# A change to a kernel

A Trainium2 kernel in raw Bass. Each change is traced through the code before it is run; then its result is given, and at the end why.

## The inputs

From the reference program:

~~~python
D_MODEL = 1024
BATCH = 1
SEQ = 512
DEPTH = 2
SWA_Q_HEADS = 8
SWA_KV_HEADS = 2
SWA_HEAD_DIM = 64
WINDOW = 128
ROT_DIM = SWA_HEAD_DIM // 4
ROPE_THETA = 500000.0
GDN_HEADS = 4
GDN_HEAD_DIM = 128
CONV_K = 4
GDN_CHUNK = 64
RET_HEADS = 4
RET_QK_DIM = 256
RET_V_DIM = 512
RET_CHUNK = 128
XPOS_THETA = 10000.0
N_GROUPS = 4
EXPERTS_PER_GROUP = 8
N_EXPERTS = N_GROUPS * EXPERTS_PER_GROUP
TOP_K = 2
D_EXPERT = 512
MOE_BLOCK = 128
EPS = 1e-6
SWA_Q_W = SWA_Q_HEADS * SWA_HEAD_DIM
SWA_KV_W = SWA_KV_HEADS * SWA_HEAD_DIM
GDN_W = GDN_HEADS * GDN_HEAD_DIM
EVEN_SPLITS = (SWA_Q_W, SWA_KV_W, SWA_KV_W, 3 * GDN_W, GDN_W, GDN_HEADS, GDN_HEADS)
EVEN_IN = SWA_Q_W + 2 * SWA_KV_W + 4 * GDN_W + 2 * GDN_HEADS
EVEN_MIX = SWA_Q_W + GDN_W
RET_QK_W = RET_HEADS * RET_QK_DIM
RET_V_W = RET_HEADS * RET_V_DIM
ODD_SPLITS = (RET_QK_W, RET_QK_W, RET_V_W, RET_V_W)
ODD_IN = 2 * RET_QK_W + 2 * RET_V_W
ODD_MIX = RET_V_W
kernel_name = 'hybrid_swa_gdn_retention_hmoe'
def setup_inputs(seed: int = 0) -> dict:
    key = jax.random.key(seed)
    ks = jax.random.split(key, 24)
    f32 = jnp.float32
    n_even = (DEPTH + 1) // 2
    n_odd = DEPTH // 2
    def normal(k, shape, scale):
        return jax.random.normal(k, shape, f32) * scale
    def gain(k, shape):
        return 1.0 + 0.02 * jax.random.normal(k, shape, f32)
    dt = jnp.exp(jax.random.uniform(ks[5], (n_even, GDN_HEADS), f32, np.log(1e-3), np.log(1e-1)))
    return {
        'x': normal(ks[0], (BATCH, SEQ, D_MODEL), 1.0),
        'ln_mix_even': gain(ks[1], (n_even, D_MODEL)),
        'w_in_even': normal(ks[2], (n_even, D_MODEL, EVEN_IN), D_MODEL ** -0.5),
        'conv_w_even': normal(ks[3], (n_even, CONV_K, 3 * GDN_W), CONV_K ** -0.5),
        'a_log_even': jnp.log(jax.random.uniform(ks[4], (n_even, GDN_HEADS), f32, 1.0, 16.0)),
        'dt_bias_even': dt + jnp.log(-jnp.expm1(-dt)),
        'q_gain_even': gain(ks[6], (n_even, SWA_HEAD_DIM)),
        'k_gain_even': gain(ks[7], (n_even, SWA_HEAD_DIM)),
        'sinks_even': normal(ks[8], (n_even, SWA_Q_HEADS), 1.0),
        'gdn_gain_even': gain(ks[9], (n_even, GDN_HEAD_DIM)),
        'w_out_even': normal(ks[10], (n_even, EVEN_MIX, D_MODEL), EVEN_MIX ** -0.5),
        'ln_mix_odd': gain(ks[11], (n_odd, D_MODEL)),
        'w_in_odd': normal(ks[12], (n_odd, D_MODEL, ODD_IN), D_MODEL ** -0.5),
        'w_out_odd': normal(ks[13], (n_odd, ODD_MIX, D_MODEL), ODD_MIX ** -0.5),
        'ln_ffn': gain(ks[14], (DEPTH, D_MODEL)),
        'w_router_group': normal(ks[15], (DEPTH, D_MODEL, N_GROUPS), D_MODEL ** -0.5),
        'b_router_group': normal(ks[16], (DEPTH, N_GROUPS), 0.01),
        'w_router_expert': normal(ks[17], (DEPTH, D_MODEL, N_EXPERTS), D_MODEL ** -0.5),
        'b_router_expert': normal(ks[18], (DEPTH, N_EXPERTS), 0.01),
        'w_gate': normal(ks[19], (DEPTH, N_EXPERTS, D_MODEL, D_EXPERT), D_MODEL ** -0.5),
        'w_up': normal(ks[20], (DEPTH, N_EXPERTS, D_MODEL, D_EXPERT), D_MODEL ** -0.5),
        'w_down': normal(ks[21], (DEPTH, N_EXPERTS, D_EXPERT, D_MODEL), D_EXPERT ** -0.5),
    }
def setup_inputs(seed=0):
    import zlib
    import numpy as np
    out = dict(_drawn_inputs(seed))
    spreads = {}
    factors = {'k_gain_even': 2.751}
    for name, (base, spread) in spreads.items():
        noise = np.random.default_rng([zlib.crc32(name.encode()), seed]).standard_normal(out[name].shape)
        drawn = base * np.exp(spread * noise) if base else spread * noise
        out[name] = jnp.asarray(drawn.astype(out[name].dtype))
    for name, factor in factors.items():
        out[name] = (out[name] * factor).astype(out[name].dtype)
    return out
~~~

## The kernel

This version passes the check below. Parts that the changes do not touch are left out, as marked.

~~~python
from contextlib import ExitStack
import numpy as np
import concourse.bass as bass
from concourse import mybir
F32 = mybir.dt.float32
F32R = mybir.dt.float32r
I32 = mybir.dt.int32
ALU = mybir.AluOpType
ACT = mybir.ActivationFunctionType
AX = mybir.AxisListType.X
P = 128
D = 1024
SEQ = 512
NT = SEQ // P
KT = D // P
# ... lines 16 to 18 left out
SLOT = 4096
# ... lines 20 to 24 left out
RH, RQ, RV = 4, 256, 512
NG, EPG, NE, DE = 4, 8, 32, 512
SLOTS = 64
NR = NG + NE
# ... lines 29 to 47 left out
    half = ADH // 8
# ... lines 49 to 64 left out
def columns(tables):
    at, n = {}, 0
    for name, a in tables.items():
        at[name] = (n, n + a.shape[1])
        n += a.shape[1]
    return at, n
def program(nc, x, ln_mix_even, w_in_even, conv_w_even, a_log_even, dt_bias_even, q_gain_even, k_gain_even,
            sinks_even, gdn_gain_even, w_out_even, ln_mix_odd, w_in_odd, w_out_odd, ln_ffn,
            w_router_group, b_router_group, w_router_expert, b_router_expert, w_gate, w_up, w_down,
            const_even, const_odd, out, upto=4):
# ... lines 75 to 81 stand in the diff
            return ctx.enter_context(nc.sbuf_tensor(name, shape, dt))
        def sem(name):
            return ctx.enter_context(nc.semaphore(name))
        def sb_twin(name, shape):
            at = -(-nc.sbuf_base // 32) * 32
# ... lines 87 to 89 left out
        X = sb("X", [P, NT, D])
        XN, XN_r = sb_twin("XN", [P, NT, D])
        HT, HT_r = sb_twin("HT", [P, KT, SEQ])
        CE = sb("CE", [P, n_even])
        gainB = sb("gainB", [P, D])
        sumsq = sb("sumsq", [P, NT])
        rstd = sb("rstd", [P, NT])
# ... lines 97 to 102 stand in the diff
        PARAMS = 16 * 7
        PB = [ctx.enter_context(nc.psum_tensor(f"bank{i}", [P, 512], F32)) for i in range(8)]
        def const(name):
            a, b = ce[name]
            return CE[:, a:b]
        ident, ones = const("ident"), const("ones")
        HTU = ring_r[:, 1, :].rearrange("p (k n) -> p k n", k=KT)
        HTU0 = ring_r[:, 4, :].rearrange("p (k n) -> p k n", k=KT)
        WU0 = ring_r[:, 5, :]
        WU = [ring_r[:, 5, :], ring_r[:, 0, :]]
        def split_mm(pe, out, lhs, rhs, first, last):
            for i, (a, b) in enumerate(((0, 0), (0, 1), (1, 0))):
                mm = pe.matmul(out, lhs[a], rhs[b], start=(first and i == 0), stop=(last and i == 2))
            return mm
# ... lines 117 to 170 left out
        for i in range(NE // 2):
            chunks += [[None]] * 6
# ... lines 173 to 180 stand in the diff
        ss_done, rstd_done, xn_done, tr_done, tr_out_a, tr_out_d = (sem(s) for s in (
            "ss_done", "rstd_done", "xn_done", "tr_done", "tr_out_a", "tr_out_d"))
        act_step, dve_step, pool_step = sem("act_step"), sem("dve_step"), sem("pool_step")
        S = {}
        def sg(name):
            if name not in S:
                S[name] = sem(name)
            return S[name]
        class Steps:
            def __init__(self, eng, s):
                self.eng, self.sem, self.n = eng, s, 0
            def __call__(self, ins):
                ins.then_inc(self.sem, 1)
                self.n += 1
            def wait(self):
                self.eng.wait_ge(self.sem, self.n)
            def then(self, ins):
                self(ins)
                self.wait()
        def alone(eng):
            eng.sem_inc(turns, 1)
        R_EVEN, R_MOE0, R_ODD, R_MOE1 = 8, 12, 12 + 32, 12 + 32 + 4
        TR_OUT = (0, 8, 12, 20, 24)
        def x_wait(eng, ph, t):
            if ph == 0:
                eng.wait_ge(x_in if t < 2 else sg("x_in_late"), 16)
# ... lines 207 to 283 stand in the diff
        qk_gain, sink_b, alog_b, dtb_b, gdn_gain = prm[:, 0:640], prm[:, 640:648], prm[:, 648:652], prm[:, 652:656], prm[:, 656:784]
        smalls = s_(400)
# ... lines 286 to 293 left out
        mixed = s_.n
# ... lines 295 to 314 left out
        def split_kvq_act(act, i):
            c, up, a = kvq_part(i)
            act.wait_ge(w_landed[c], landed(c))
            act.copy(up[:, a], slot_of(c)[:, a]).then_inc(sg("e_upper"), 1)
        def split_kvq_pool(pool):
            for i in range(6):
                c, up, a = kvq_part(i)
                pool.wait_ge(sg("e_upper"), i + 1)
                pool.tensor_tensor(ring_r[:, c, a], slot_of(c)[:, a], up[:, a].bitcast(F32), ALU.subtract).then_inc(sg("e_lower"), 1)
        def gdn_part(a, n):
            return a.rearrange("p (k s n) -> p k s n", k=KT, s=4)[:, :, n % 4, :]
        def split_gdn_act(act, n):
# ... lines 327 to 335 left out
            act.copy(gdn_part(WU0, n), gdn_part(slot_of(c), n)).then_inc(sg("e_upper"), 1)
        def split_gdn_pool(pool, n):
            c = gdn_at[n // 4]
            pool.wait_ge(sg("e_upper"), E_GDN + n + 1)
            pool.tensor_tensor(gdn_part(ring_r[:, c % RING, :], n), gdn_part(slot_of(c), n), gdn_part(WU0, n).bitcast(F32), ALU.subtract).then_inc(sg("e_lower"), 1)
# ... lines 341 to 816 left out
        def gdn_dve(dve, step):
# ... lines 818 to 826 left out
            for pair in pairs:
# ... lines 828 to 850 left out
                for h in pair:
# ... lines 852 to 854 left out
                    def products(b, rest):
                        kk = H.bank[b][:, :].rearrange("p (t s n) -> p t s n", t=2, s=2)
# ... lines 857 to 869 left out
                for h in pair:
                    H = heads[h % 2]
                    dve.wait_ge(sg("d_T"), nth(h, 0, LEVELS))
                    dve.tensor_tensor(H.Tc, bc("diag", HB), H.Cc, ALU.subtract).then_inc(sg("d_Tm"), 1)
# ... lines 874 to 879 left out
                for lv in range(LEVELS):
# ... lines 881 to 887 left out
                    for h in pair:
# ... lines 889 to 896 left out
                        elif lv == LEVELS - 2:
                            step.then(dve.tensor_tensor(H.TTm[lo, :, lo], H.TTc[lo], b[lo], ALU.subtract))
                            dve.tensor_tensor(H.TTm[hi, :, hi], H.TTc[hi], b[hi], ALU.subtract).then_inc(sg("d_T"), 1)
                        else:
                            dve.tensor_tensor(H.TTc, H.TTc if lv else bc("diag", HB), b, ALU.subtract).then_inc(sg("d_T"), 1)
                    for h in pair if 0 < lv < LEVELS - 1 else ():
# ... lines 903 to 905 left out
                        dve.tensor_tensor(H.Tc, H.Tc, sq4(H.bank[2]), ALU.subtract).then_inc(sg("d_Tm"), 1)
                for h in pair:
                    dve.memset(heads[h % 2].St, 0.0).then_inc(sg("d_S"), 1)
                for n in range(NT):
                    for h in pair:
# ... lines 911 to 913 left out
                        dve.scalar_tensor_tensor(H.St, H.St, H.eGB[:, n, P - 1:P], H.bank[2][:, 0:GD], ALU.mult, ALU.add).then_inc(sg("d_S"), 1)
                for h in pair:
# ... lines 916 to 918 left out
                        step(dve.scalar_tensor_tensor(H.og[:, t, :], H.og[:, t, :], H.o_rs[:, t:t + 1], gdn_gain, ALU.mult, ALU.mult))
# ... lines 920 to 926 stand in the diff
                t, g = n // 2, n % 2
                if n >= 4:
                    pe.wait_ge(sg("m_tr_d"), n - 3)
                for j in range(4):
                    mm = pe.transpose(PB[n % 4][:, j * P:(j + 1) * P], XN[:, t, g * 512 + j:(g + 1) * 512:4], ident)
                mm.then_inc(sg("m_tr"), 1)
            for n in range(8):
                t, half = n // 2, n % 2
# ... lines 935 to 948 stand in the diff
                act.wait_ge(sg("m_tr"), n + 1)
                act.copy(YTU[:, 4 * g:4 * g + 4, t * P:(t + 1) * P], PB[n % 4][:, :].rearrange("p (k q) -> p k q", k=4)).then_inc(sg("m_tr_a"), 1)
        def oute_dve(dve):
            for n in range(8):
# ... lines 953 to 967 stand in the diff
        s_.n, s_.size = 0, CO_AT
        tg = lambda a: a.rearrange("p (t n) -> p t n", t=NT)
        OH, OHG = tg(r32(s_(NT * P))), tg(s_(NT * P))
        XG, XTt = s_(D), s_(D).rearrange("p (k n) -> p k n", k=KT)
        SIL, HHT = s_(512), s_(512)
        YU, YL = r32(s_(D)), r32(s_(D))
        OTG = [s_(512) for _ in range(2)]
# ... lines 975 to 981 stand in the diff
        EL, EL2, dd, oh1, oh2 = (tg(s_(NT * EPG)) for _ in range(5))
        gmax, vmax, m1, m2, e2, gate1, gate2, rsg = (s_(NT) for _ in range(8))
        M1, M2, POSM, GG = (tg(s_(NT * NE)) for _ in range(4))
        MMz = s_((NT + 1) * NE)
# ... lines 986 to 992 stand in the diff
                         **dict.fromkeys(("comb", "added"), 8 * PAIRS))
        def route_of(name):
            return next((by for by, stages in ROUTE.items() if name in stages), None)
        def moe_sem(l, name):
            return sg(route_of(name) or (f"m_{name}" if name in PER_LAYER else f"m{l}_{name}"))
# ... lines 998 to 1005 left out
        def moe_wait(l, name, value):
            if by := route_of(name):
                return sg(by), l * len(ROUTE[by]) + ROUTE[by].index(name) + value
# ... lines 1009 to 1040 stand in the diff
            pe.wait_ge(*mw("masks", 1))
            pe.matmul(PB[5][:, 0:(NT + 1) * NE], const("before"), MMz, start=True, stop=False)
            for u in range(NT):
                mm = pe.matmul(PB[5][:, (u + 1) * NE:(NT + 1) * NE], ones, MM[:, u:u + 1, :].to_broadcast([P, NT - u, NE]), start=False, stop=(u == NT - 1))
            mm.then_inc(ms("counts"), 1)
# ... lines 1046 to 1052 stand in the diff
            act.activation(e2, m2, ACT.Exp).then_inc(ms("rexp"), 1)
        def route_dve(dve, l, step):
# ... lines 1055 to 1065 stand in the diff
            one_hot(dve, step, ohg, dg)
            step.then(dve.tensor_tensor(EL4, LG[:, :, NG:NR].rearrange("p t (g e) -> p t e g", g=NG),
                                        ohg[:, :, None, :].to_broadcast([P, NT, EPG, NG]), ALU.mult))
# ... lines 1069 to 1076 left out
            dve.tensor_tensor(m2, m2, m1, ALU.subtract).then_inc(ms("ediff"), 1)
            for M, oh in ((M1, oh1), (M2, oh2)):
                step(dve.tensor_tensor(M.rearrange("p t (g e) -> p t g e", g=NG), ohg[:, :, :, None].to_broadcast([P, NT, NG, EPG]),
                                       oh[:, :, None, :].to_broadcast([P, NT, NG, EPG]), ALU.mult))
# ... lines 1081 to 1086 stand in the diff
            step.then(dve.tensor_scalar(POSM, POSM, -1.0, None, ALU.add))
        def gates_dve(dve, l, step):
            ms = lambda n: moe_sem(l, n)
            mw = lambda n, v: moe_wait(l, n, v)
            bt = lambda a: a[:, :, None].to_broadcast([P, NT, NE])
# ... lines 1092 to 1100 left out
            dve.tensor_copy(cnt[:, :], cnt_f).then_inc(ms("routed"), 1)
            dve.wait_ge(*mw("routed", 1))
        BX, BH, BOT, BY, BC = PB[0:2], PB[2], PB[3], PB[4:6], PB[6:8]
        BG, BU = BX
        def freed(l, q, n):
# ... lines 1106 to 1119 stand in the diff
                    mm = pe.matmul(BX[half][:, :], OH[:, t, :], part[:, t, half * 512:(half + 1) * 512], start=(t + i == 0), stop=(t == NT - 1 and i == 1))
            return mm
        def xt_mm(pe, g):
# ... lines 1123 to 1130 stand in the diff
            return mm
        def ot_gates(act, b):
# ... lines 1133 to 1182 left out
        def experts_pe(pe, l):
            ms = lambda n: moe_sem(l, n)
            mw = lambda n, v: moe_wait(l, n, v)
# ... lines 1186 to 1300 left out
        def experts_act(act, l, step):
# ... lines 1302 to 1318 left out
            def pair(i, b):
# ... lines 1320 to 1325 left out
                act.copy(HHT, BH[:, :]).then_inc(ms("ht_out"), 1)
# ... lines 1327 to 1334 left out
            act.wait_ge(*mw("routed", 1))
            n_most = act.value_load(cnt[0:1, 0:1], min_val=0, max_val=SEQ)
            with act.If(n_most > SLOTS):
                with act.Fori(1, SEQ // SLOTS) as b:
                    with act.Fori(0, PAIRS) as i:
# ... lines 1340 to 1347 left out
                        act.copy(HHT, BH[:, :]).then_inc(over_done(l, "v_ht_out"), 1)
# ... lines 1349 to 1351 left out
        def experts_dve(dve, l, step):
            ms = lambda n: moe_sem(l, n)
            mw = lambda n, v: moe_wait(l, n, v)
# ... lines 1355 to 1360 left out
            def one_hots(i):
                return dve.tensor_tensor(by_pair(OH), pair_slots, of_pair(POSM, i), ALU.is_equal)
            def gated(i):
# ... lines 1364 to 1370 stand in the diff
                dve.wait_ge(*mw("up", i + 1))
                hidden_mul(dve, b).then_inc(ms("hh"), 1)
# ... lines 1373 to 1376 left out
            def add(i, m):
# ... lines 1378 to 1380 left out
                dve.tensor_tensor(x_part(m), x_part(m), BC[m % 2][:, :], ALU.add).then_inc(ms("added"), 1)
# ... lines 1382 to 1414 left out
            with dve.If(n_most < SLOTS + 1):
                for m in range(8):
                    add(last, m)
                    if m % 2:
                        dve.wait_ge(*mw("added", 8 * last + m + 1))
                        dve.sem_inc(resid, 1)
                    if m % 2 and l == 0:
                        norm_dve(dve, 2, m // 2 - 1)
            with dve.If(n_most > SLOTS):
# ... lines 1424 to 1426 left out
                with dve.Fori(1, SEQ // SLOTS) as b:
                    dve.tensor_scalar(POSM, POSM, -float(SLOTS), None, ALU.add).then_inc(ms("v_pos"), 1)
                    dve.wait_ge(ms("v_pos"), b)
                    alone(dve)
                    with dve.Fori(0, PAIRS) as i:
                        n = (b - 1) * PAIRS + i
                        one_hots(i).then_inc(over_done(l, "v_ones"), 1)
                        dve.wait_ge(*over_wait(l, "v_ones", n))
# ... lines 1435 to 1441 stand in the diff
                        hidden_mul(dve, 0).then_inc(over_done(l, "v_hh"), 1)
                        dve.wait_ge(*over_wait(l, "v_y_upper", n))
# ... lines 1444 to 1451 left out
                dve.sem_inc(resid, NT)
# ... lines 1453 to 1469 left out
        def overflow_sp(sp, l):
            ms = lambda n: moe_sem(l, n)
            mw = lambda n, v: moe_wait(l, n, v)
            sp.wait_ge(*mw("routed", 1))
            n_most = sp.value_load(cnt[0:1, 0:1], min_val=0, max_val=SEQ)
            with sp.If(n_most > SLOTS):
                sp.wait_ge(*mw("y", NE))
# ... lines 1477 to 1503 left out
        def split_act(act, j):
# ... lines 1505 to 1510 left out
            for q in range(4):
                at = slice(q * SLOT // 4, (q + 1) * SLOT // 4)
                act.copy(WU[j % 2][:, at], slot_of(c)[:, at]).then_inc(sg("r_upper"), 1)
        def split_pool(pool, j):
            c = odd_at[odd_order[j]][1]
            for q in range(4):
                at = slice(q * SLOT // 4, (q + 1) * SLOT // 4)
# ... lines 1518 to 1523 left out
        def ret_qk_pe(pe, h):
            j, c, w = odd_chunk("qk", h)
            w = [a.rearrange("p (k s n) -> p k s n", k=KT, s=2) for a in w]
            for s in range(2):
                for par in range(2):
                    if h:
                        pe.wait_ge(sg("r_o_out"), NT * (h - 1) + 2 * s + par + 1)
# ... lines 1531 to 1535 left out
        def ret_pe(pe):
            ret_qk_pe(pe, 0)
            for h in range(RH):
                j, c, w = odd_chunk("v", h)
                w = [a.rearrange("p (k n) -> p k n", k=KT) for a in w]
                for t in range(NT):
                    if t >= 2:
                        pe.wait_ge(sg("r_v_out"), NT * h + t - 1)
                    elif h:
                        pe.wait_ge(resid, R_MOE0 + 8 * h - 1 + t)
# ... lines 1546 to 1571 left out
                else:
# ... lines 1573 to 1579 left out
                    ret_out_pe(pe, h, 1)
# ... lines 1581 to 1586 stand in the diff
            if t < 2:
# ... lines 1588 to 1595 left out
        def ret_yt_pe(pe, h, t):
# ... lines 1597 to 1599 left out
            else:
                pe.wait_ge(sg("r_ytl"), NT * h + t - 1)
            for j in range(4):
                mm = pe.transpose(PB[6 + t % 2][:, j * P:(j + 1) * P], OY[:, t, j:512:4], ident)
            mm.then_inc(sg("r_tr"), 1)
        def ret_out_pe(pe, h, n):
# ... lines 1606 to 1609 left out
                pe.wait_ge(sg("r_zs"), NT * h + n + 3)
# ... lines 1611 to 1616 stand in the diff
                mm = split_mm(pe, PB[4 + n % 2][:, :], [a[:, t, j, :] for a in (YTr, YTl)],
                              [a[:, j, half * 512:(half + 1) * 512] for a in w], j == 0, j == 3)
            mm.then_inc(sg("r_out"), 1)
        def ret_act(act, step):
            act.wait_ge(odd_in, 16)
            at = lambda name, h: odd_at[name, h][0]
# ... lines 1623 to 1625 left out
            def yt_out(h, t):
                act.wait_ge(sg("r_tr"), NT * h + t + 1)
                act.copy(YTr[:, t], PB[6 + t % 2][:, :].rearrange("p (j q) -> p j q", j=4)).then_inc(sg("r_yt"), 1)
            for h in range(RH):
                split_act(act, at("z", h))
                for t in range(NT):
                    act.wait_ge(sg("r_v"), NT * h + t + 1)
                    act.copy(VO[:, t, :], PB[4 + t % 2][:, :]).then_inc(sg("r_v_out"), 1)
                z_out(h, 0)
                split_act(act, at("qk", h + 1) if h < RH - 1 else at("out", h))
                for t in range(NT):
                    act.wait_ge(sg("r_o"), NT * h + t + 1)
                    step.then(act.activation(OY[:, t, :], PB[t][:, :], ACT.Square, accum_out=r_ss[:, t:t + 1]))
                    act.copy(OY[:, t, :], PB[t][:, :]).then_inc(sg("r_o_out"), 1)
# ... lines 1640 to 1649 left out
        def ret_pool(pool, step):
            at = lambda name, h: odd_at[name, h][0]
            for h in range(RH):
                split_pool(pool, at("z", h))
                split_pool(pool, at("qk", h + 1) if h < RH - 1 else at("out", h))
                pool.wait_ge(sg("r_o_out"), NT * (h + 1))
# ... lines 1656 to 1660 left out
        def ret_dve(dve, step):
            dve.wait_ge(odd_in, 16)
            cs, sn = const_odd_("xcos"), const_odd_("xsin")
            def rotate(h, which):
                for s, R in which:
# ... lines 1666 to 1673 left out
                    dve.tensor_tensor(R[:, 1, :], rtmp[2], rtmp[3], ALU.add).then_inc(sg("r_rot"), 1)
                    step.wait()
                    dve.wait_ge(sg("r_rot"), 2 * h + s + 1)
            def yt_lower(h, t):
                dve.wait_ge(sg("r_yt"), NT * h + t + 1)
                dve.tensor_tensor(YTl[:, t], PB[6 + t % 2][:, :].rearrange("p (j q) -> p j q", j=4), YTr[:, t].bitcast(F32), ALU.subtract).then_inc(sg("r_ytl"), 1)
            both = ((0, QR), (1, KR))
            rotate(0, both)
            for h in range(RH):
# ... lines 1683 to 1697 left out
                for n in range(8):
                    t, half = n // 2, n % 2
                    dve.wait_ge(sg("r_out"), 8 * h + n + 1)
# ... lines 1701 to 1709 stand in the diff
        for c in range(c_oute - 2, c_oute):
# ... lines 1711 to 1722 left out
        stored = sem("stored")
# ... lines 1724 to 1726 left out
        def _(sp):
            tokens = x[0].rearrange("(t p) d -> p t d", p=P)
            sp.dma_start(X[:, 0:2, :], tokens[:, 0:2, :]).then_inc(x_in, 16)
            sp.dma_start(X[:, 2:4, :], tokens[:, 2:4, :]).then_inc(sg("x_in_late"), 16)
            sp.dma_start(CE[:, :], const_even).then_inc(consts_in, 16)
# ... lines 1732 to 1753 left out
            for t in range(NT):
                sp.wait_ge(resid, R_END - NT + t + 1 if upto == 4 else R_END)
                sp.dma_start(out[0].rearrange("(t p) d -> p t d", p=P)[:, t, :], X[:, t, :]).then_inc(stored, 16)
            sp.wait_ge(stored, 16 * NT)
        @block.gpsimd
        def _(pool):
# ... lines 1760 to 1765 left out
            for dst, src in ((qk_gain[:, 0:512].rearrange("p (h d) -> p h d", h=AH), q_gain_even[0:1, None, :].to_broadcast([P, AH, ADH])),
# ... lines 1767 to 1771 left out
                pool.dma_start(dst, src).then_inc(params_in, 16)
            pool.dma_start(cwr[0:48, :], conv_w_even[0].rearrange("i (c n) -> (i c) n", n=P)).then_inc(params_in, 16)
# ... lines 1774 to 1780 stand in the diff
            for n in range(4, 4 * GH):
                split_gdn_pool(pool, n)
# ... lines 1783 to 1805 stand in the diff
            norm_act(act, 0)
            norm_act_out(act, 0, lambda n: split_kvq_act(act, (n - 3) // 2) if n in (3, 5) else None)
# ... lines 1808 to 1810 left out
            gdn_act(act, step)
# ... lines 1812 to 1819 stand in the diff
                    split_act(act, 0)
                    norm_act(act, 2)
# ... lines 1822 to 1825 left out
        def _(dve):
# ... lines 1827 to 1831 left out
            gdn_dve(dve, step)
# ... lines 1833 to 1839 stand in the diff
                    norm_dve_out(dve, 2)
                    ret_dve(dve, step)
        @block.tensor
        def _(pe):
            norm_pe(pe, 0)
            attn_pe(pe)
            gdn_pe(pe)
# ... lines 1847 to 1853 stand in the diff
                    norm_pe(pe, 2)
# ... lines 1855 to 1874 left out
~~~

## The check

Each version is built for the chip and then run in the instruction-level simulator with its race detector on. The run must end, and the outputs must be finite and agree with the reference within bounds. A version can fail by a data race, a semaphore race, a deadlock, NaN or inf, wrong values, a read of memory that it has not written, or a refusal by the build. The simulator fills memory that was never written with NaN and refuses most reads of bytes that still belong to an earlier tile.

## Change 1, to the kernel above

~~~diff
--- before.py
+++ after.py
@@ -75,7 +75,7 @@
     tab_even, tab_odd = constants()
     ce, n_even = columns(tab_even)
     co, n_odd = columns(tab_odd)
-    gains = [ln_mix_even[0:1, :], ln_ffn[0:1, :], ln_mix_odd[0:1, :], ln_ffn[1:2, :]]
+    gains = {0: ln_mix_even[0:1, :], 2: ln_mix_odd[0:1, :]}
     ctx = ExitStack()
     with ctx:
         def sb(name, shape, dt=F32):
@@ -97,6 +97,7 @@
         mhalf = sb("mhalf", [P, 64])
         WR = sb("WR", [P, KT, NR])
         br = sb("br", [P, NR])
+        gcol = sb("gcol", [P, 2, KT])
         SCR_N = 12600
         CO_AT = SCR_N - n_odd
         SCR, SCR_r = sb_twin("SCR", [P, SCR_N])
@@ -173,8 +174,8 @@
         def landed(c):
             return 16 * sum(len(chunks[d]) for d in range(c % RING, c + 1, RING))
         w_landed = [sem(f"w_landed{s}") for s in range(RING)]
-        x_in, consts_in, params_in, odd_in, gain_in, router_in = (sem(s) for s in (
-            "x_in", "consts_in", "params_in", "odd_in", "gain_in", "router_in"))
+        x_in, consts_in, params_in, odd_in, gain_in, router_in, gcol_in = (sem(s) for s in (
+            "x_in", "consts_in", "params_in", "odd_in", "gain_in", "router_in", "gcol_in"))
         mhalf_set = sem("mhalf_set")
         turns = sem("turns")
         resid = sem("resid")
@@ -207,77 +208,59 @@
             else:
                 eng.wait_ge(resid, [0, 2 * (t + 1), R_EVEN + t + 1, R_ODD - 8 + 2 * (t + 1)][ph])
         def norm_act(act, ph):
-            if ph == 1:
-                act.wait_ge(sg("m_tr"), 8)
-            if ph == 3:
-                act.wait_ge(sg("r_tr"), NT * RH)
             for t in range(NT):
-                x_wait(act, ph, t)
-                act.activation(XN[:, t, :], X[:, t, :], ACT.Square, accum_out=sumsq[:, t:t + 1]).then_inc(ss_done, 1)
+                square_act(act, ph, t)
+        def square_act(act, ph, t):
+            x_wait(act, ph, t)
+            act.activation(XN[:, t, :], X[:, t, :], ACT.Square, accum_out=sumsq[:, t:t + 1]).then_inc(ss_done, 1)
         def norm_act_out(act, ph, after=lambda n: None):
-            if ph in (0, 2):
-                if ph:
-                    act.wait_ge(*moe_wait(0, "y", NE))
-                for n in range(8):
-                    t, kk = n // 2, n % 2
-                    act.wait_ge(tr_done, 8 * ph + n + 1)
-                    act.copy((HTU if ph else HTU0)[:, 4 * kk:4 * kk + 4, t * P:(t + 1) * P], PB[n % 4][:, :].rearrange("p (k q) -> p k q", k=4)).then_inc(tr_out_a, 1)
-                    after(n)
-                return
-            for n in range(0, 8, 2):
+            if ph:
+                act.wait_ge(*moe_wait(0, "y", NE))
+            for n in range(8):
                 t, kk = n // 2, n % 2
                 act.wait_ge(tr_done, 8 * ph + n + 1)
-                act.copy(HT[:, 4 * kk:4 * kk + 4, t * P:(t + 1) * P], PB[n % 4][:, :].rearrange("p (k q) -> p k q", k=4)).then_inc(tr_out_a, 1)
+                act.copy((HTU if ph else HTU0)[:, 4 * kk:4 * kk + 4, t * P:(t + 1) * P], PB[n % 4][:, :].rearrange("p (k q) -> p k q", k=4)).then_inc(tr_out_a, 1)
+                after(n)
         def norm_pool(pool, ph, step, tiles=range(NT)):
             for t in tiles:
                 if ph and t == 0:
-                    pool.wait_ge(xn_done, NT * ph)
+                    pool.wait_ge(*(moe_wait(0, "routed", 1) if ph == 2 else (xn_done, NT * (ph // 2 + 1))))
                 pool.wait_ge(ss_done, NT * ph + t + 1)
                 step.then(pool.tensor_scalar(rstd[:, t:t + 1], sumsq[:, t:t + 1], 1.0 / D, EPS, ALU.mult, ALU.add))
                 pool.tensor_tensor(rstd[:, t:t + 1], rstd[:, t:t + 1], mhalf[:, 0:1], ALU.pow).then_inc(rstd_done, 1)
         def gain_pool(pool, ph):
             if ph:
-                pool.wait_ge(xn_done, NT * ph)
+                pool.wait_ge(xn_done, NT)
             pool.dma_start(gainB[:, :], gains[ph].to_broadcast([P, D])).then_inc(gain_in, 16)
         def norm_dve(dve, ph, t):
             if t < 0 or ph >= upto:
                 return
             dve.wait_ge(rstd_done, NT * ph + t + 1)
-            dve.wait_ge(gain_in, 16 * (ph + 1))
+            dve.wait_ge(gain_in, 16 * (ph // 2 + 1))
             x_wait(dve, ph, t)
             dve.scalar_tensor_tensor(XN[:, t, :].rearrange("p (a c) -> p c a", a=2), X[:, t, :].rearrange("p (c a) -> p c a", a=2),
                                      rstd[:, t:t + 1], gainB[:, :].rearrange("p (c a) -> p c a", a=2),
                                      ALU.mult, ALU.mult).then_inc(xn_done, 1)
         def norm_dve_out(dve, ph):
-            if ph in (0, 2):
-                for n in range(8):
-                    t, kk = n // 2, n % 2
-                    dve.wait_ge(tr_out_a, TR_OUT[ph] + n + 1)
-                    at = (slice(None), slice(4 * kk, 4 * kk + 4), slice(t * P, (t + 1) * P))
-                    dve.tensor_tensor(HT_r[at], PB[n % 4][:, :].rearrange("p (k q) -> p k q", k=4), (HTU if ph else HTU0)[at].bitcast(F32), ALU.subtract).then_inc(tr_out_d, 1)
-                return
-            for n in range(1, 8, 2):
+            for n in range(8):
                 t, kk = n // 2, n % 2
-                dve.wait_ge(tr_done, 8 * ph + n + 1)
-                dve.tensor_copy(HT[:, 4 * kk:4 * kk + 4, t * P:(t + 1) * P], PB[n % 4][:, :].rearrange("p (k q) -> p k q", k=4)).then_inc(tr_out_d, 1)
-        def norm_pe(pe, ph, between=None):
+                dve.wait_ge(tr_out_a, TR_OUT[ph] + n + 1)
+                at = (slice(None), slice(4 * kk, 4 * kk + 4), slice(t * P, (t + 1) * P))
+                dve.tensor_tensor(HT_r[at], PB[n % 4][:, :].rearrange("p (k q) -> p k q", k=4), (HTU if ph else HTU0)[at].bitcast(F32), ALU.subtract).then_inc(tr_out_d, 1)
+        def norm_pe(pe, ph):
             if ph == 0:
                 pe.wait_ge(consts_in, 16)
             for n in range(8):
                 t, kk = n // 2, n % 2
-                pe.wait_ge(xn_done, NT * ph + t + 1)
+                pe.wait_ge(xn_done, NT * (ph // 2) + t + 1)
                 if n >= 4:
-                    pe.wait_ge((tr_out_a, tr_out_d)[1 if ph in (0, 2) else n % 2], TR_OUT[ph] + (n - 4 if ph in (0, 2) else (n - 4) // 2) + 1)
+                    pe.wait_ge(tr_out_d, TR_OUT[ph] + n - 3)
                 for j in range(4):
                     k = 4 * kk + j
                     mm = pe.transpose(PB[n % 4][:, j * P:(j + 1) * P], XN[:, t, (k % 2) * 512 + k // 2:(k % 2 + 1) * 512:4], ident)
                 mm.then_inc(tr_done, 1)
-                if between and kk and t:
-                    between(t - 1)
             pe.wait_ge(tr_out_a, TR_OUT[ph + 1])
             pe.wait_ge(tr_out_d, TR_OUT[ph + 1])
-            if between:
-                between(NT - 1)
         s_ = Carve(SCR, SCR_N)
         prm = s_(640 + 8 + 4 + 4 + 128)
         cwr, cw = s_(128), s_(48)
@@ -920,7 +903,11 @@
                     step.wait()
                     dve.wait_ge(sg("d_zt"), h + 1)
                     dve.tensor_tensor(zs_at(h), H.og, t4(H.bank[0][:, :]), ALU.mult).then_inc(sg("d_y"), 1)
-        YTU = SCR_r[:, mixed:mixed + 2 * 2048].rearrange("p (k n) -> p k n", k=KT)
+        YTU, YTL = (SCR_r[:, mixed + a:mixed + a + 4096].rearrange("p (k n) -> p k n", k=KT) for a in (0, 4096))
+        raw_at = (mixed + 8192, 0)
+        def raw(l, t):
+            a = raw_at[l] + t % 2 * 1024
+            return SCR[:, a:a + 1024].rearrange("p (k n) -> p k n", k=KT)
         def oute_pe(pe):
             pe.wait_ge(sg("d_y"), GH)
             for n in range(8):
@@ -935,14 +922,16 @@
                 pe.wait_ge(sg("m_tr_d"), 2 * t + 2)
                 if n >= 2:
                     pe.wait_ge(resid, n - 1)
+                router_pe(pe, 0, n)
                 for g in range(2):
                     w = [ring_r[:, i, :].rearrange("p (k n) -> p k n", k=4) for i in (4 + g, (c_oute + g) % RING)]
                     for j in range(4):
                         if n == 0:
                             pe.wait_ge(sg("e_lower"), E_OUT + 4 * g + j + 1)
-                        mm = split_mm(pe, PB[4 + n % 2][:, :], [a[:, 4 * g + j, t * P:(t + 1) * P] for a in (YTU, HT_r)],
+                        mm = split_mm(pe, PB[4 + n % 2][:, :], [a[:, 4 * g + j, t * P:(t + 1) * P] for a in (YTU, YTL)],
                                       [a[:, j, half * 512:(half + 1) * 512] for a in w], g + j == 0, g == 1 and j == 3)
                 mm.then_inc(sg("m_out"), 1)
+            router_pe(pe, 0, 8)
         def oute_act(act):
             for n in range(8):
                 t, g = n // 2, n % 2
@@ -953,15 +942,14 @@
                 t, g = n // 2, n % 2
                 at = (slice(None), slice(4 * g, 4 * g + 4), slice(t * P, (t + 1) * P))
                 dve.wait_ge(sg("m_tr_a"), n + 1)
-                dve.tensor_tensor(HT_r[at], PB[n % 4][:, :].rearrange("p (k q) -> p k q", k=4), YTU[at].bitcast(F32), ALU.subtract).then_inc(sg("m_tr_d"), 1)
+                dve.tensor_tensor(YTL[at], PB[n % 4][:, :].rearrange("p (k q) -> p k q", k=4), YTU[at].bitcast(F32), ALU.subtract).then_inc(sg("m_tr_d"), 1)
+            router_gain(dve, 0)
             for n in range(8):
                 t, half = n // 2, n % 2
                 dve.wait_ge(sg("m_out"), n + 1)
                 xs = X[:, t, half * 512:(half + 1) * 512]
                 dve.tensor_tensor(xs, xs, PB[4 + n % 2][:, :], ALU.add).then_inc(resid, 1)
-                if half:
-                    norm_dve(dve, 1, t - 1)
-            norm_dve(dve, 1, NT - 1)
+                router_dve(dve, 0, n)
         def r32(a):
             return SCR_r[:, s_.n - a.shape[1]:s_.n]
         PAIRS = NE // 2
@@ -975,7 +963,6 @@
         OT = [SCR_r[:, s_.n - 1024 + 512 * b:s_.n - 512 + 512 * b] for b in range(2)]
         GSL = s_(2)
         XNU = HT_r[:, :, :].rearrange("p k n -> p (k n)").rearrange("p (t n) -> p t n", t=NT)
-        LT = XG[:, 0:512]
         LG = tg(s_(NT * NR))
         dg, eg, selg, ohg = (tg(s_(16)) for _ in range(4))
         EL4 = s_(NT * 32).rearrange("p (t e g) -> p t e g", t=NT, g=NG)
@@ -986,7 +973,7 @@
         MM = tg(MMz[:, 0:NT * NE])
         cnt_f = s_(1)
         cnt = sb("cnt", [P, 1], I32)
-        ROUTE = dict(m_route_pe=("logitsT", "logits", "counts"), m_route_dve=("logitsT_out", "gdiff", "ediff", "masks", "routed"))
+        ROUTE = dict(m_route_pe=("logits0", "logits1", "logits2", "logits3", "counts"), m_route_dve=("gain", "gdiff", "ediff", "masks", "routed"))
         PER_LAYER = dict(rexp=2, xn_upper=NT, xn_lower=NT,
                          **dict.fromkeys(("oh", "ohg", "ot", "ot_out", "gs_out", "gate", "up", "sil", "hh", "ht", "ht_out"), PAIRS),
                          **dict.fromkeys(("gat", "xg", "xt", "xt_out", "y", "y_upper", "y_lower"), NE),
@@ -1009,32 +996,96 @@
             return moe_sem(l, name), value + l * PER_LAYER.get(name, 0)
         def one_hot(dve, step, out_oh, diff):
             n = out_oh.shape[2]
-            step.then(dve.tensor_scalar(out_oh, diff, 0.0, None, ALU.is_equal))
-            step.then(dve.tensor_tensor(out_oh, out_oh, const("first")[:, None, 0:n].to_broadcast([P, NT, n]), ALU.mult))
+            step.then(dve.scalar_tensor_tensor(out_oh, diff, 0.0, const("first")[:, None, 0:n].to_broadcast([P, NT, n]), ALU.is_equal, ALU.mult))
             step.then(dve.tensor_reduce(vmax, out_oh, AX, ALU.max))
             step.then(dve.tensor_tensor(out_oh, out_oh, vmax[:, :, None].to_broadcast([P, NT, n]), ALU.is_equal))
         def route_pool(pool, l):
             if l:
-                pool.wait_ge(*moe_wait(0, "logits", 1))
+                pool.wait_ge(*moe_wait(0, "logits3", 1))
                 pool.wait_ge(*moe_wait(0, "routed", 1))
             pool.dma_start(WR[:, :, 0:NG], k_rows(w_router_group[l], 0, NG)).then_inc(router_in, 16)
             pool.dma_start(WR[:, :, NG:NR], k_rows(w_router_expert[l], 0, NE)).then_inc(router_in, 16)
             pool.dma_start(br[:, 0:NG], b_router_group[l:l + 1, :].to_broadcast([P, NG])).then_inc(router_in, 16)
             pool.dma_start(br[:, NG:NR], b_router_expert[l:l + 1, :].to_broadcast([P, NE])).then_inc(router_in, 16)
+        R_BANK = PB[6]
+        def raw_bank(t, kk):
+            return PB[2 * (t % 2) + kk]
+        def raw_pe(pe, l, t):
+            ph = 2 * l + 1
+            x_wait(pe, ph, t)
+            if t == 0:
+                pe.wait_ge(*((sg("r_o_out"), NT * RH) if l else (sg("m_tr_d"), 8)))
+            if t >= 2:
+                pe.wait_ge(tr_out_a, TR_OUT[ph] + t - 1)
+                pe.wait_ge(tr_out_d, TR_OUT[ph] + t - 1)
+            for kk in range(2):
+                for j in range(4):
+                    mm = pe.transpose(raw_bank(t, kk)[:, j * P:(j + 1) * P], X[:, t, 4 * kk + j:D:KT], ident)
+                mm.then_inc(tr_done, 1)
         def logits_pe(pe, l, t):
+            ph = 2 * l + 1
             if t == 0:
-                pe.wait_ge(router_in, 64 * (l + 1))
-            pe.wait_ge(tr_out_a, TR_OUT[2 * l + 1] + t + 1)
-            pe.wait_ge(tr_out_d, TR_OUT[2 * l + 1] + t + 1)
+                pe.wait_ge(*moe_wait(l, "gain", 1))
+                if l:
+                    pe.wait_ge(sg("r_ytl"), NT * RH)
+            pe.wait_ge(tr_out_a, TR_OUT[ph] + t + 1)
+            pe.wait_ge(tr_out_d, TR_OUT[ph] + t + 1)
             for k in range(KT):
-                mm = pe.matmul(PB[6][0:NR, t * P:(t + 1) * P], WR[:, k, :], HT[:, k, t * P:(t + 1) * P], start=(k == 0), stop=(k == KT - 1))
-            if t == NT - 1:
-                mm.then_inc(moe_sem(l, "logitsT"), 1)
-            for u in range(NT) if t == NT - 1 else ():
-                pe.wait_ge(*moe_wait(l, "logitsT_out", 1))
-                mm = pe.transpose(PB[7][:, u * NR:(u + 1) * NR], LT[0:NR, u * P:(u + 1) * P], ident[0:NR, 0:NR])
-            if t == NT - 1:
-                mm.then_inc(moe_sem(l, "logits"), 1)
+                mm = pe.matmul(R_BANK[:, t * NR:(t + 1) * NR], raw(l, t)[:, k, :], WR[:, k, :], start=(k == 0), stop=(k == KT - 1))
+            mm.then_inc(moe_sem(l, f"logits{t}"), 1)
+        def router_pe(pe, l, n):
+            if n == 4:
+                raw_pe(pe, l, 0)
+            if n == 5:
+                logits_pe(pe, l, 0)
+            if n == 6:
+                raw_pe(pe, l, 1)
+            if n == 7:
+                raw_pe(pe, l, 2)
+                logits_pe(pe, l, 1)
+            if n == 8:
+                logits_pe(pe, l, 2)
+                raw_pe(pe, l, 3)
+                logits_pe(pe, l, 3)
+        def raw_out(eng, copy, l, t, kk):
+            ph = 2 * l + 1
+            eng.wait_ge(tr_done, 8 * ph + 2 * t + kk + 1)
+            if t >= 2:
+                eng.wait_ge(*moe_wait(l, f"logits{t - 2}", 1))
+            return copy(raw(l, t)[:, 4 * kk:4 * kk + 4, :], raw_bank(t, kk)[:, :].rearrange("p (k q) -> p k q", k=4))
+        def by_parity(a):
+            return a.rearrange("p (a c) -> p c a", a=2)
+        def by_pairs(a):
+            return a.rearrange("p (c a) -> p c a", a=2)
+        def router_act(act, l):
+            ph = 2 * l + 1
+            act.wait_ge(*((sg("r_tr"), NT * RH) if l else (sg("m_tr"), 8)))
+            def upper(t):
+                act.wait_ge(rstd_done, NT * ph + t + 1)
+                act.activation(by_parity(XNU[:, t, :]), by_pairs(X[:, t, :]), ACT.Copy, scale=rstd[:, t:t + 1]).then_inc(moe_sem(l, "xn_upper"), 1)
+            for t in range(NT):
+                square_act(act, ph, t)
+                if t < 2:
+                    upper(t)
+                raw_out(act, act.copy, l, t, 0).then_inc(tr_out_a, 1)
+                if t >= 2:
+                    upper(t)
+        def router_gain(dve, l):
+            dve.wait_ge(router_in, 64 * (l + 1))
+            dve.wait_ge(gcol_in, 16)
+            dve.tensor_tensor(WR[:, :, :], WR[:, :, :], gcol[:, l, :, None].to_broadcast([P, KT, NR]), ALU.mult).then_inc(moe_sem(l, "gain"), 1)
+        def lower_dve(dve, l, t):
+            dve.wait_ge(*moe_wait(l, "xn_upper", t + 1))
+            dve.scalar_tensor_tensor(by_parity(XN_r[:, t, :]), by_pairs(X[:, t, :]), rstd[:, t:t + 1], by_parity(XNU[:, t, :].bitcast(F32)),
+                                     ALU.mult, ALU.subtract).then_inc(moe_sem(l, "xn_lower"), 1)
+        def router_dve(dve, l, n):
+            if n in (3, 5, 6, 7):
+                t = {3: 0, 5: 1, 6: 2, 7: 3}[n]
+                if n == 7:
+                    dve.wait_ge(resid, (R_EVEN, R_ODD)[l])
+                raw_out(dve, dve.tensor_copy, l, t, 1).then_inc(tr_out_d, 1)
+                if n != 6:
+                    lower_dve(dve, l, min(t, 2))
         def route_pe(pe, l):
             ms = lambda n: moe_sem(l, n)
             mw = lambda n, v: moe_wait(l, n, v)
@@ -1046,7 +1097,6 @@
         def route_act(act, l):
             ms = lambda n: moe_sem(l, n)
             mw = lambda n, v: moe_wait(l, n, v)
-            split_tokens_act(act, l)
             act.wait_ge(*mw("gdiff", 1))
             act.activation(eg, dg, ACT.Exp).then_inc(ms("rexp"), 1)
             act.wait_ge(*mw("ediff", 1))
@@ -1055,11 +1105,9 @@
             ms = lambda n: moe_sem(l, n)
             mw = lambda n, v: moe_wait(l, n, v)
             bt = lambda a, n: a[:, :, None].to_broadcast([P, NT, n])
-            dve.wait_ge(*mw("logitsT", 1))
-            dve.tensor_copy(LT[0:NR, :], PB[6][0:NR, :]).then_inc(ms("logitsT_out"), 1)
-            dve.wait_ge(*mw("logits", 1))
-            dve.wait_ge(router_in, 64 * (l + 1))
-            step.then(dve.tensor_tensor(LG, tg(PB[7][:, 0:NT * NR]), br[:, None, :].to_broadcast([P, NT, NR]), ALU.add))
+            dve.wait_ge(*mw("logits3", 1))
+            step.then(dve.tensor_tensor(LG, tg(R_BANK[:, 0:NT * NR]), bt(rstd[:, :], NR), ALU.mult))
+            step.then(dve.tensor_tensor(LG, LG, br[:, None, :].to_broadcast([P, NT, NR]), ALU.add))
             step.then(dve.tensor_reduce(gmax, LG[:, :, 0:NG], AX, ALU.max))
             dve.tensor_tensor(dg, LG[:, :, 0:NG], bt(gmax, NG), ALU.subtract).then_inc(ms("gdiff"), 1)
             dve.wait_ge(*mw("gdiff", 1))
@@ -1081,6 +1129,7 @@
             step(dve.memset(MMz[:, NT * NE:(NT + 1) * NE], 0.0))
             step.wait()
             dve.tensor_tensor(MM, M1, M2, ALU.add).then_inc(ms("masks"), 1)
+            lower_dve(dve, l, NT - 1)
             dve.wait_ge(*mw("counts", 1))
             dve.wait_ge(*mw("masks", 1))
             step.then(dve.scalar_tensor_tensor(POSM, tg(PB[5][:, 0:NT * NE]), 1.0, MM, ALU.add, ALU.mult))
@@ -1106,14 +1155,6 @@
             return moe_wait(l, ("gate", "up", "y")[q // 2], n if q < 4 else 2 * n)
         def one(e):
             return slice(e, e + 1) if isinstance(e, int) else bass.ds(e, 1)
-        def split_tokens_act(act, l):
-            act.wait_ge(*moe_wait(l, "logitsT", 1))
-            for t in range(NT):
-                act.copy(XNU[:, t, :], XN[:, t, :]).then_inc(moe_sem(l, "xn_upper"), 1)
-        def split_tokens_pool(pool, l):
-            for t in range(NT):
-                pool.wait_ge(*moe_wait(l, "xn_upper", t + 1))
-                pool.tensor_tensor(XN_r[:, t, :], XN[:, t, :], XNU[:, t, :].bitcast(F32), ALU.subtract).then_inc(moe_sem(l, "xn_lower"), 1)
         def gather_mm(pe, half):
             for t in range(NT):
                 for i, part in enumerate((XNU, XN_r)):
@@ -1123,8 +1164,9 @@
             for j in range(4):
                 mm = pe.transpose(BX[g][:, j * P:(j + 1) * P], XG[:, g * 512 + j:(g + 1) * 512:4], ident)
             return mm
-        def xt_copy(dve, g):
-            return dve.tensor_copy(XTt[:, g:KT:2, :], BX[g][:, :].rearrange("p (k n) -> p k n", k=4))
+        def xt_copy(dve, l, g):
+            return dve.tensor_tensor(XTt[:, g:KT:2, :], BX[g][:, :].rearrange("p (k n) -> p k n", k=4),
+                                     gcol[:, l, g:KT:2, None].to_broadcast([P, 4, P]), ALU.mult)
         def ot_mm(pe):
             for t in range(NT):
                 mm = pe.transpose(BOT[:, t * P:(t + 1) * P], OHG[:, t, :], ident)
@@ -1364,7 +1406,7 @@
                 return dve.tensor_tensor(by_pair(OHG), by_pair(OH).bitcast(F32), of_pair(GG, i), ALU.mult)
             def x_out(i, g):
                 dve.wait_ge(*mw("xt", 2 * i + g + 1))
-                xt_copy(dve, g).then_inc(ms("xt_out"), 1)
+                xt_copy(dve, l, g).then_inc(ms("xt_out"), 1)
             def hidden(i, b):
                 dve.wait_ge(*mw("sil", i + 1))
                 dve.wait_ge(*mw("gs_out", i + 1))
@@ -1435,7 +1477,7 @@
                         gated(i).then_inc(over_done(l, "v_oh"), 1)
                         dve.wait_ge(*over_wait(l, "v_xt", n))
                         for g in range(2):
-                            xt_copy(dve, g)
+                            xt_copy(dve, l, g)
                         ot_ones(dve, 0).then_inc(over_done(l, "v_xt_out"), 1)
                         dve.wait_ge(*over_wait(l, "v_sil", n))
                         dve.wait_ge(*over_wait(l, "v_u1", n))
@@ -1581,6 +1623,7 @@
                     ret_yt_pe(pe, h, 3)
                     for n in range(2, 8):
                         ret_out_pe(pe, h, n)
+                    router_pe(pe, 1, 8)
         def ret_z_pe(pe, h, t):
             j, c, w = odd_chunk("z", h)
             w = [a.rearrange("p (k n) -> p k n", k=KT) for a in w]
@@ -1611,6 +1654,8 @@
             else:
                 pe.wait_ge(resid, R_MOE0 + 8 * h + n - 1)
             pe.wait_ge(sg("r_ytl"), NT * h + t + 1)
+            if h == RH - 1:
+                router_pe(pe, 1, n)
             for j in range(4):
                 if n == 0:
                     pe.wait_ge(sg("r_lower"), 4 * i + j + 1)
@@ -1701,9 +1746,10 @@
                     xs = X[:, t, half * 512:(half + 1) * 512]
                     dve.wait_ge(resid, R_MOE0 + 8 * h)
                     dve.tensor_tensor(xs, xs, PB[4 + n % 2][:, :], ALU.add).then_inc(resid, 1)
-                    if half and h == RH - 1:
-                        norm_dve(dve, 3, t - 1)
-            norm_dve(dve, 3, NT - 1)
+                    if h == RH - 1:
+                        if n == 1:
+                            router_gain(dve, 1)
+                        router_dve(dve, 1, n)
         released = {c_kv: (sg("a_proj"), 4), c_q: (sg("a_proj"), 8)}
         for h in range(GH):
             released[gdn_at[h]] = (sg("d_z"), h + 1)
@@ -1774,7 +1820,7 @@
             if upto > 1:
                 route_pool(pool, 0)
             if upto > 1:
-                gain_pool(pool, 1)
+                pool.dma_start(gcol[:, :, :], ln_ffn.rearrange("l (p k) -> p l k", p=P)).then_inc(gcol_in, 16)
             for n in range(4):
                 split_gdn_pool(pool, n)
             attn_pool(pool, step)
@@ -1783,23 +1829,19 @@
             gdn_pool(pool, step)
             if upto > 1:
                 norm_pool(pool, 1, step)
-                pool.wait_ge(resid, R_EVEN)
-                pool.dma_start(SCR[:, CO_AT:SCR_N], const_odd).then_inc(odd_in, 16)
                 if upto > 2:
                     gain_pool(pool, 2)
-                split_tokens_pool(pool, 0)
+                pool.wait_ge(*moe_wait(0, "logits3", 1))
+                pool.dma_start(SCR[:, CO_AT:SCR_N], const_odd).then_inc(odd_in, 16)
             if upto > 2:
                 if upto > 3:
                     route_pool(pool, 1)
                 norm_pool(pool, 2, step)
                 split_pool(pool, 0)
                 split_pool(pool, 1)
-                if upto > 3:
-                    gain_pool(pool, 3)
                 ret_pool(pool, step)
             if upto > 3:
                 norm_pool(pool, 3, step)
-                split_tokens_pool(pool, 1)
         @block.scalar
         def _(act):
             step = Steps(act, act_step)
@@ -1812,8 +1854,7 @@
             oute_act(act)
             for l in range(2):
                 if upto > 2 * l + 1:
-                    norm_act(act, 2 * l + 1)
-                    norm_act_out(act, 2 * l + 1)
+                    router_act(act, l)
                     route_act(act, l)
                     experts_act(act, l, step)
                 if l == 0 and upto > 2:
@@ -1833,7 +1874,6 @@
             oute_dve(dve)
             for l in range(2):
                 if upto > 2 * l + 1:
-                    norm_dve_out(dve, 2 * l + 1)
                     route_dve(dve, l, step)
                     experts_dve(dve, l, step)
                 if l == 0 and upto > 2:
@@ -1847,7 +1887,6 @@
             oute_pe(pe)
             for l in range(2):
                 if upto > 2 * l + 1:
-                    norm_pe(pe, 2 * l + 1, lambda t, l=l: logits_pe(pe, l, t))
                     route_pe(pe, l)
                     experts_pe(pe, l)
                 if l == 0 and upto > 2:
~~~

### Trace

1. The hunks, in order.
- `gains` becomes a dict for phases 0 and 2. New SBUF `gcol` [P,2,KT] (64 bytes per partition) and semaphore `gcol_in`.
- `norm_act` is split into `square_act`; the phase 1 and 3 branches leave `norm_act_out`, `norm_dve_out` and `norm_pe`; the `xn_done` and `gain_in` counts are rebased.
- `YTL` moves from `HT_r` to SCR; `raw` buffers are added in SCR; `router_pe`, `router_gain` and `router_dve` enter the output projection.
- `LT` goes; the stages in `ROUTE` change; `one_hot` is fused.
- New `raw_pe`, `raw_out` (banks 0 to 3), `router_act`, `lower_dve`; `logits_pe` (bank 6) is rewritten.
- `route_dve` reads `rstd` and bank 6, and calls `lower_dve(l, NT - 1)`.
- `split_tokens_*` go; `xt_copy` multiplies by `gcol`.
- Retention calls the router functions at the last head; the Pool, Activation, DVE and PE programs are re-plumbed.

2. Feature order. `X[:, t, 4 * kk + j:D:KT]` puts feature 8p+k on partition p. The old path took XN[(k%2)*512 + k//2 + 4p], which under the parity layout is feature 2(k//2 + 4p) + k%2 = 8p+k, the same, so WR still matches. `ln_ffn.rearrange("l (p k) -> p l k", p=P)` gives gcol[p,l,k] = gain of 8p+k. In `xt_copy`, column block j of group g is k = 2j+g, which is `g:KT:2`. The algebra (gain in WR, rstd after the matmul, bias last) is the reference's.

3. Rebased counts. `xn_done` is now incremented only in phases 0 and 2, so phase 2 waits 4+t+1 and `norm_pool` waits 4 for ph 1 and 8 for ph 3. `gain_in` reaches 16 and 32, matching `16 * (ph // 2 + 1)`. `tr_done` gains 4 tiles x 2 = 8 in phase 1, and `tr_out_a` and `tr_out_d` gain 4 each, matching TR_OUT 8 to 12 and 20 to 24. `ss_done` and `rstd_done` still gain 4 per phase.

4. Can the interleave deadlock for l=0? At n=4 PE has resid 3, and `raw_pe(0)` needs resid 2. DVE at n=3 waits `tr_done` 10, which those transposes give. At n=5 `logits_pe(0)` needs `tr_out_a` 9, given after square(0), upper(0) and the copy, and `tr_out_d` 9, given by DVE at n=3. At n=6 `raw_pe(1)` needs resid 4. At n=7 `raw_pe(2)` needs resid 6 and output counts 9; then logits1 needs 10. DVE n=6 waits `tr_done` 14 and logits0, both available. DVE n=7 adds, raising resid to 8; PE at n=8 runs logits2 (`tr_out_d` 11, from DVE n=6), raw_pe(3) (resid 8), and logits3 after both copies. DVE's `raw_out(3)` waits `tr_done` 16 and logits1. The cycle is not closed, so progress is made.

5. Banks 0 to 3 and 6. Tile t uses banks 2(t%2) and 2(t%2)+1; at t=2 PE waits for both outputs of tile 0. The first use for l=0 waits `m_tr_d` 8, which follows `m_tr_a` 8. Projection outputs use banks 4 and 5. Each logits group in bank 6 finishes before the next `start=True`; by the Trainium skill's PSUM page, a `first_mm` clears bits, not data, so earlier columns stay. At l=1 the first logits wait `r_ytl` 16, the last read of bank 6 by the transposes' consumers.

6. Raw slots and HT. Tile 2 overwrites slot 0 only after logits0, tile 3 slot 1 after logits1. `XNU` aliases HT, and `YTL` no longer lives there, so writing XNU while the projection runs is harmless; Activation's `m_tr` 8 wait also covers PE's earlier work. The const_odd DMA now waits logits3. The carve at `mixed` and the retention carve sit in omitted lines, so whether raw fits there, and what raw at 0 covers for l=1, cannot be decided.

7. Operand legality. `xt_copy` has one PSUM input. The Copy ACTIVATE uses a [P,1] scale in SBUF. `lower_dve` reads only SBUF. `logits_pe` multiplies fp32 by fp32 into 36 columns of one bank. Nothing conflicts with the stated rules.

8. XN and the token split. Activation's square writes XN[:, t], then `upper(t)` waits `rstd_done` and raises `xn_upper`; `lower_dve` waits `xn_upper` t+1 before overwriting XN_r[:, t]. That orders square, Pool's rstd[t], and DVE's lower for tiles 0, 1 and 2.

9. The new whole-tile read of `rstd`. In `route_dve`:
`dve.wait_ge(*mw("logits3", 1))`
`step.then(dve.tensor_tensor(LG, tg(R_BANK[:, 0:NT * NR]), bt(rstd[:, :], NR), ALU.mult))`
This reads rstd columns 0 to 3. Who orders column 3? Pool writes it twice (`tensor_scalar`, then `pow`), the second with `.then_inc(rstd_done, 1)`. For l=0 that count is 8. No DVE line in phase 1 waits `rstd_done` any more, since `norm_dve(dve, 1, ...)` was removed.

10. Is there an indirect path? DVE's last `xn_upper` wait before this read is in router_dve n=7, `lower_dve(l, min(t, 2))`, t=2, count 3. Activation's trip for t=3 is `square_act`, then `raw_out(...)` raising `tr_out_a`, and only then, because of `if t >= 2: upper(t)`, the wait `rstd_done` 8. So `xn_upper` 3 covers rstd columns 0 to 2 only.
The logits3 chain is PE waiting `tr_out_a` 12 and `tr_out_d` 12. `tr_out_a` 12 follows square(3) but precedes Activation's wait on rstd(3). `tr_out_d` 12 is DVE's own. `raw_pe(3)` waits resid and earlier output counts. None passes through Pool's fourth pow.

11. Is the later wait enough? `lower_dve(l, NT - 1)`, which waits `xn_upper` 4, stands after the `masks` increment, well behind the LG multiply. Pool's own waits on logits3 run the other way. All of `route_dve`'s opening lines stand in the diff, so no hidden wait lies between. For l=1 the same gap appears, with `rstd_done` 16.

12. How likely is a bad value? After square(3), Pool needs two tiny operations, while Activation copies 512 columns, PE runs eight matmuls and DVE then starts. Pool normally wins, so the values would probably be right in a timed run. The engines are independent and meet only through semaphores, as the Trainium skill's architecture page states, so this is timing, not order.

13. Remaining places. WR is reloaded for l=1 only after logits3 and routed of l=0. `router_gain` waits `router_in` and `gcol_in`, and PE waits `gain`. Pool's phase 2 rstd waits `routed`, which follows lower_dve(3) and so Activation's upper(3). The shared route semaphores each rise on one engine, in listed order. These close.

14. Weighing. Counts, algebra and progress hold. The one fault found is DVE's read of rstd[:, 3] unordered with Pool's write of it, on both layers. A detector that follows semaphore order should report it whatever the timing. The unseen carve is a lesser risk. The forecast is a data race on `rstd`, first in layer 0's routing.

Verdict before the run: it fails with a data race (chance of passing: 12 in 100).

### Result

The version failed with a data race.

~~~text
RaceCondition: Single-core race (core 0)
READ(rstd) without proper synchronization with prior op WRITE(rstd) which is Pool instruction #81, but this READ is only synchronized with Pool instructions through #79.
Prior Instruction I-519 :  PL TensorTensor wait:S[pool_step]>=17 out=[dt.float32@rstd_set+3:[[4, 128], [1, 1]]] in=[dt.float32@rstd_set+3:[[4, 128], [1, 1]], dt.float32@mhalf_set:[[64, 128], [1, 1]]] op=AluOpType.pow  update:S[rstd_done]++1
Current Instruction I-2809 : DVE TensorTensor wait:S[m_route_pe]>=4 out=[dt.float32@SCR_set+7170:[[12600, 128], [1, 144]]] in=[dt.float32@bank6_set:[[512, 128], [1, 144]], dt.float32@rstd_set:[[4, 128], [1, 4], [0, 36]]] op=AluOpType.mult  update:S[dve_step]++1
~~~

## Trying a fix

Steps 9 to 11 found this. DVE I-2809 waits `m_route_pe` for 4 (`logits3`) and reads all four `rstd` columns. Pool I-519, instruction #81, writes column 3 by `pow`, while DVE is ordered only through #79. A direct `rstd_done` wait supplies 8, then 16.

~~~diff
--- before.py
+++ after.py
@@ -1107,4 +1107,5 @@
             bt = lambda a, n: a[:, :, None].to_broadcast([P, NT, n])
             dve.wait_ge(*mw("logits3", 1))
+            dve.wait_ge(rstd_done, NT * (2 * l + 2))
             step.then(dve.tensor_tensor(LG, tg(R_BANK[:, 0:NT * NR]), bt(rstd[:, :], NR), ALU.mult))
             step.then(dve.tensor_tensor(LG, LG, br[:, None, :].to_broadcast([P, NT, NR]), ALU.add))
~~~

The wait counts every `pow` through phase 1 or 3, so column 3 is ordered before the multiply in both layers. Pool's phase 2 writes wait for `routed`, which DVE raises later, so the count stays safe. Pool needs only the fourth square, already issued without DVE's help, so no cycle arises. The remaining risk is a hidden fault: the raw slots in SCR rest on left-out carve lines, and layer 1 has not been reached. Chance of passing: 75 in 100.

The patched version passed the check.

The run confirms that the waits for 8 and 16 close the race and that no second fault lay behind it in the simulator; the patched version was not run on a chip. It cures the fault and gives up no part of the change. Calling `lower_dve(l, NT - 1)` before the multiply would also order it. The forecast's "already issued without DVE's help" is false: the fourth square waits for `resid` 8 in layer 0 and for `R_ODD` in layer 1, and DVE's adds raise both. Those adds stand before the new wait in DVE's program, so the wait still closes no cycle.

## Why change 1 failed

The deciding rule is the Trainium skill's architecture page: engines run in parallel and synchronize only through semaphores. Before the change, `norm_dve` waited `rstd_done` for each tile before it read that column; its phase 1 and 3 calls are removed, and the whole-tile read is new. On a chip a late Pool could give tile 3 wrong scales, and so wrong router logits; no chip run is shown.

The trace in hindsight. Steps 9 to 11 decided it, and they hold.

Step 5 errs in one detail: `r_ytl` 16 is the read of tile 3 in bank 7 (`PB[6 + t % 2]`), while the last read of bank 6 there raises 15, so the wait at 16 still covers it.

Step 12, on Pool normally winning, is a guess about timing that no chip run shows. Step 6 left the carve at `mixed` and the contents under `raw` for layer 1 open because the lines are left out. The patched version passes, which settles those doubts for the simulator. The layer 1 gap was not reached in the failing run; it follows from the same lines.

To carry over. When a change defers a per-tile scale to one read of the whole scale tile, check that the reader's waits cover the writer's last column. A wait on the matmul that feeds the same instruction need not carry it.
